# A change to a kernel

A Trainium2 kernel in Tile. Each change is traced through the code before it is run; then its result is given, and at the end why.

## The inputs

From the reference program:

~~~python
D_MODEL = 1024
BATCH = 1
SEQ = 2048
DEPTH = 1
HEAD_DIM = 64
A_HEADS = 6
A_WIDTH = A_HEADS * HEAD_DIM
DILATED_PATTERNS = ((128, 1), (512, 4), (2048, 16))
B_HEADS = 6
B_NOPE = 64
B_ROPE = 32
B_VDIM = 64
Q_RANK = 192
KV_RANK = 128
B_WIDTH = B_HEADS * B_VDIM
ROPE_THETA = 10000.0
QBLOCK = 128
C_GROUPS = 4
C_GROUP_DIM = 64
C_WIDTH = C_GROUPS * C_GROUP_DIM
CHUNK = 128
MIX_WIDTH = A_WIDTH + B_WIDTH + C_WIDTH
D_FF = 4 * D_MODEL
ALPHA = (2 * DEPTH) ** 0.25
BETA = (8 * DEPTH) ** -0.25
EPS = 1e-5
NEG_INF = -1e30
OFF_CQ = 3 * A_WIDTH
OFF_CKV = OFF_CQ + Q_RANK
OFF_KPE = OFF_CKV + KV_RANK
OFF_U = OFF_KPE + B_ROPE
OFF_V = OFF_U + C_WIDTH
P_IN = OFF_V + C_WIDTH
kernel_name = 'hybrid_dilated_mla_sgu_deepnorm_encoder'
_first_inputs = setup_inputs
_narrow_inputs = setup_inputs
~~~

The reference program's inputs, by name, type and shape:

~~~text
x: float32 [1, 2048, 1024]
w_in: float32 [1, 1024, 2016]
q_norm: float32 [1, 192]
w_q_up: float32 [1, 192, 576]
kv_norm: float32 [1, 128]
w_kv_up: float32 [1, 128, 768]
sgu_ln_g: float32 [1, 256]
sgu_ln_b: float32 [1, 256]
sgu_w: float32 [1, 4, 128, 128]
sgu_b: float32 [1, 4, 128]
mix_norm: float32 [1, 1024]
w_out: float32 [1, 1024, 1024]
ln1_g: float32 [1, 1024]
ln1_b: float32 [1, 1024]
w_ff1: float32 [1, 1024, 4096]
b_ff1: float32 [1, 4096]
w_ff2: float32 [1, 4096, 1024]
b_ff2: float32 [1, 1024]
ln2_g: float32 [1, 1024]
ln2_b: float32 [1, 1024]
~~~

## The kernel

This version passes the check below. Parts that the changes do not touch are left out, as marked.

~~~python
import math
from contextlib import ExitStack
import numpy as np
import concourse.bass as bass
import concourse.tile as tile
from concourse import mybir
from concourse._compat import with_exitstack
from concourse.masks import make_identity
F32 = mybir.dt.float32
F32R = mybir.dt.float32r
AF = mybir.ActivationFunctionType
ALU = mybir.AluOpType
AX = mybir.AxisListType
PSUM = bass.MemoryType.PSUM
DRAM = bass.MemoryType.DRAM
S = 2048
DM = 1024
DFF = 4096
P = 128
NH = 6
HD = 64
EPS = 1e-5
ALPHA = 2.0 ** 0.25
TB = 512
NB = S // TB
NT = S // P
KD = DM // P
SLOPES = [float(np.float32(2.0 ** (-8.0 * (i + 1) / NH))) for i in range(NH)]
# ... lines 29 to 35 stand in the diff
G_GAP = 3
G_STEP = 2
# ... lines 38 to 49 stand in the diff
@with_exitstack
def hybrid_layer(ctx: ExitStack, tc: tile.TileContext, a):
    nc = tc.nc
    act, dve, pool, pe, sp = nc.scalar, nc.vector, nc.gpsimd, nc.tensor, nc.sync
    def sbuf(es, name, side="left", bufs=1):
        return es.enter_context(tc.tile_pool(name=name, bufs=bufs, side=side, reuse_waits="tile"))
    cpool = sbuf(ctx, "const")
    sm = sbuf(ctx, "small", bufs=2)
    dpool = ctx.enter_context(tc.tile_pool(name="scratch", bufs=1, space=DRAM))
    ppool = ctx.enter_context(tc.tile_pool(name="psum", bufs=1, space=PSUM))
    BANKS = dict(st=3, mx=4, av=1)
    def bank(kind, nm, shape=(P, TB)):
        return ppool.tile(list(shape), F32, tag=kind, name=nm, bufs=BANKS[kind])
    ident = cpool.tile([P, P], F32, name="ident")
    make_identity(nc, ident)
    ones = cpool.tile([P, 2], F32, name="ones")
    pool.memset(ones, 1.0)
    mhalf = cpool.tile([P, 16], F32, name="mhalf")
    pool.memset(mhalf, -0.5)
    dt_ = lambda shape, nm: dpool.tile(shape, F32, name=nm)
    r_d = [dt_([2, TB], f"r_d{i}") for i in range(NB)]
    qa_d = [[dt_([P, S], f"qa_d{i}{x}") for x in "hl"] for i in range(3)]
    ka_d = [[dt_([P, S], f"ka_d{i}{x}") for x in "hl"] for i in range(3)]
    va_d = dt_([S, NH * HD], "va_d")
    qn_d = [dt_([P, S], f"qn_d{i}") for i in range(3)]
    kn_d = [dt_([P, S], f"kn_d{i}") for i in range(3)]
    qp_d = [dt_([P, S], f"qp_d{i}") for i in range(2)]
    kp_d = dt_([32, S], "kp_d")
    uv_d = [dt_([P, 4, TB], f"uv_d{i}") for i in range(NB)]
    vb_d = dt_([3, P, NT, P], "vb_d")
    y_d = [[dt_([P, TB], f"y_d{i}_{b}") for b in range(NB)] for i in range(8)]
    x1T_d = [dt_([P, KD, S // 2], f"x1T_d{i}") for i in range(2)]
    xb_d = [dt_([TB, DM], f"xb_d{i}") for i in range(NB)]
    hid_d = [[dt_([P, 4, TB], f"hid_d{i}_{j}") for j in range(NB)] for i in range(8)]
    def dma(out, in_):
        sp.dma_start(f(out) if out.dtype == F32R else out, f(in_) if in_.dtype == F32R else in_)
    def put(out, in_):
        act.dma_start(f(out) if out.dtype == F32R else out, f(in_) if in_.dtype == F32R else in_)
    def mm3(ps, wh, wl, xh, xl, first, last, reopen=False):
        pe.matmul(ps, wh, xh, start=first, stop=False, skip_group_check=reopen)
        pe.matmul(ps, wl, xh, start=False, stop=False, skip_group_check=reopen)
        pe.matmul(ps, wh, xl, start=False, stop=last, skip_group_check=reopen)
    def rstd(sp_pool, out, var, n, scale, tag):
        t = sp_pool.tile([P, 16], F32, tag=tag, name=tag)
        dve.tensor_scalar(t[:, :n], var, scale, EPS, ALU.mult, ALU.add)
        pool.tensor_tensor(out, t[:, :n], mhalf[:, :n], op=ALU.pow)
    def bcast(ap, n=P):
        return ap.to_broadcast([n, ap.shape[-1]])
    def load_x(pl, b, eng, bufs=1):
        xs = []
        for k in range(KD):
# ... lines 101 to 104 left out
            act.copy(xh, xr)
            eng.tensor_tensor(xl, xr, f(xh), op=ALU.subtract)
            xs.append((xh, xl))
        return xs
    def load_wf(pl, nm, src, tag, bufs, w=1024, two=False, raw=None):
        wr = (raw or pl).tile([P, 1024], F32, tag="wfr", name=f"wfr{nm}", bufs=2)
        if two:
            dma(wr[0:64, :w], src)
            dma(wr[64:128, :w], src)
# ... lines 114 to 120 left out
    def latent_columns():
        with ExitStack() as es:
# ... lines 123 to 154 left out
            def norm(b, craw):
                cn = [op.tile([P, 3, TB], F32R, tag=f"cn{x}", name=f"cn{x}{b}", bufs=1) for x in "hl"]
                for g, tiles in ((0, (0, 1)), (1, (2,))):
                    rb = op.tile([P, TB], F32, tag="rb", name=f"rb{b}{g}")
# ... lines 159 to 173 left out
            def spill(src, dst, nm):
                st = op.tile([P, TB], F32, tag="st", name=f"sp{nm}", bufs=4)
                act.copy(st, src)
                put(dst, st)
            def rotate(pe_, sw, rows, tb, dst, nm, cs):
                t1 = op.tile([P, TB], F32, tag="st", name=f"rt1{nm}", bufs=4)
                t2 = op.tile([P, TB], F32, tag="st", name=f"rt2{nm}", bufs=4)
# ... lines 181 to 184 left out
            def up_project(b, craw, cn, ws):
                w0, w1, w2 = ws
# ... lines 187 to 190 left out
                kr = op.tile([P, TB], F32, tag="st", name=f"kr{b}", bufs=4)
                dve.tensor_copy(kr[0:32], craw[64:96, 1])
                ks = op.tile([P, TB], F32, tag="st", name=f"ks{b}", bufs=4)
# ... lines 194 to 217 left out
                for t in range(4):
# ... lines 219 to 221 left out
                    st = op.tile([P, TB], F32, tag="st", name=f"spv{b}_{t}", bufs=4)
# ... lines 223 to 225 left out
            def gating_columns(b, xs, i):
# ... lines 227 to 232 left out
                st = op.tile([P, TB], F32, tag="st", name=f"tm{i}_{b}", bufs=4)
                act.copy(st, ps)
                yield
                pt = bank("mx", f"pt{i}_{b}", (P, 4, P))
# ... lines 237 to 241 left out
            ws = [load_wf(wp, "c0", a["wf"][0], "wc", 7)]
# ... lines 243 to 269 left out
    def projection():
        with ExitStack() as es:
# ... lines 272 to 284 left out
                wsr = op.tile([P, 4, P], F32, tag="st", name="wsr")
# ... lines 286 to 288 left out
            def token_major(ps, nm):
                st = op.tile([P, TB], F32, tag="st", name=f"tm{nm}")
                act.copy(st, ps)
                pt = bank("mx", f"pt{nm}", (P, 4, P))
# ... lines 293 to 295 left out
            def gate(b, UV):
                U, V = UV[:, :, 0:256], UV[:, :, 256:512]
# ... lines 298 to 307 left out
                for j in range(4):
                    dve.scalar_tensor_tensor(V[:, j], V[:, j], mv[:, j, 0:1], lng, ALU.subtract, ALU.mult)
                    dve.scalar_tensor_tensor(V[:, j], V[:, j], rv[:, j:j + 1], lnb, ALU.mult, ALU.add)
                    act.copy(vh[:, j], V[:, j])
                    yield
                for j in range(4):
                    pool.tensor_tensor(vl[:, j], V[:, j], f(vh[:, j]), op=ALU.subtract)
                    if j % 2:
                        yield
                for q in range(2):
                    ps = bank("mx", f"psc{b}_{q}", (P, 2, 4, 64))
                    for g2 in range(2):
                        g = 2 * q + g2
                        gs = slice(g * 64, (g + 1) * 64)
                        mm3(ps[:, g2], wsh[:, g], wsl[:, g], vh[:, :, gs], vl[:, :, gs], True, True)
                        dve.scalar_tensor_tensor(U[:, :, gs], ps[:, g2], bs[:, g:g + 1], U[:, :, gs], ALU.add, ALU.mult)
                    yield
                sc = op.tile([P, 4], F32, tag="sc", name=f"sc{b}")
                for j in range(4):
                    jk = op.tile([P, 256], F32, tag="jk", name=f"jk{b}_{j}", bufs=1)
                    dve.tensor_tensor_reduce(jk, U[:, j], U[:, j], 1.0, 0.0, ALU.mult, ALU.add, sc[:, j:j + 1])
                rc = op.tile([P, 4], F32, tag="rc", name=f"rc{b}")
                rstd(op, rc, sc, 4, 1.0 / 256, "rst")
                yield
                for j in range(4):
                    dve.tensor_scalar(U[:, j], U[:, j], rc[:, j:j + 1], None, ALU.mult)
                yield
                for ft in range(2):
                    pt = bank("mx", f"pst{b}_{ft}")
                    for j in range(4):
                        pe.transpose(pt[:, j * P:(j + 1) * P], U[:, j, ft * P:(ft + 1) * P], ident)
                    st = op.tile([P, TB], F32, tag="st", name=f"sty{b}_{ft}")
                    act.copy(st, pt)
                    put(y_d[6 + ft][b], st)
                    yield
            def gates():
                for b in range(NB):
                    UV = up.tile([P, 4, 512], F32, tag="UV", name=f"UV{b}")
                    dma(UV, uv_d[b])
                    for _ in range(G_GAP):
                        yield
                    yield from gate(b, UV)
            side = [gates()]
            def step_side():
                while side:
                    if next(side[0], 1) == 1:
                        side.pop(0)
                    else:
                        return
            for b in range(NB):
                tb = slice(b * TB, (b + 1) * TB)
                xs = load_x(xp, b, dve, 10)
                for i in range(4, 13):
                    w = load_wf(wp, f"{b}_{i}", a["wf"][3 + i], "w", 2)
                    if b == 0 and i == 4:
                        consts()
                    ps = bank("mx", f"psp{b}_{i}")
                    for k in range(KD):
                        kc = slice(k * P, (k + 1) * P)
                        mm3(ps, w[0][:, kc], w[1][:, kc], xs[k][0], xs[k][1], k == 0, k == KD - 1)
                        if k % G_STEP == 0:
                            step_side()
                        if k < KD - 1:
                            yield
                    if i < 10:
# ... lines 373 to 380 stand in the diff
                        hp = i - 10
                        pt = token_major(ps, f"{b}_{i}")
                        va = op.tile([P, 4, P], F32, tag="va", name=f"va{b}_{i}")
                        act.copy(va, pt)
                        dma(va_d[tb, hp * P:(hp + 1) * P].rearrange("(t p) c -> p t c", p=P), va)
                    yield
            while side:
                step_side()
    def latent(done):
        SC = 96.0 ** -0.5
        LAG = LLAG
        es, es0 = ExitStack(), ExitStack()
        qp = sbuf(es, "mq", "right", 3)
        ep = sbuf(es, "me", "right", ME)
        fp = sbuf(es, "mf", "right")
        kp = sbuf(es, "mk1", "right")
        k0 = sbuf(es0, "mk0", "right")
        dp = es.enter_context(tc.tile_pool(name="md", bufs=3, space=DRAM))
        sets = (k0, kp)
        K = [[sets[i].tile([97, S], F32R, name=f"K{x}{i}") for x in "HL"] for i in range(2)]
        VV = {}
        vraw = {}
        def split_k(t, rows, raw, c):
            act.copy(t[0][rows, c], raw[rows])
            dve.tensor_tensor(t[1][rows, c], raw[rows], f(t[0][rows, c]), op=ALU.subtract)
        def load_k(h, b):
            tb = slice(b * TB, (b + 1) * TB)
            raw = qp.tile([96, TB], F32, tag="raw", name=f"kr{h}_{b}", bufs=2)
            dma(raw[0:64], kn_d[h // 2][(h % 2) * 64:(h % 2) * 64 + 64, tb])
            rows = slice(0, 64)
            if h < 2:
                dma(raw[64:96], kp_d[:, tb])
                rows = slice(0, 96)
                if b == 0:
                    pool.memset(f(K[h][0][96:97]), 1.0)
            return lambda: split_k(K[h % 2], rows, raw, tb)
        def load_v(h, c):
            if c == 0:
                VV[h] = sets[h % 2].tile([P, NT, P], F32R, tag="VV", name=f"VV{h}")
            raw = qp.tile([P, 8, 64], F32, tag="vraw", name=f"vraw{h}_{c}", bufs=1)
            t = slice(8 * c, 8 * c + 8)
            dma(raw, vb_d[h // 2][:, t, (h % 2) * 64:(h % 2) * 64 + 64])
            def split():
                act.copy(VV[h][:, t, 0:64], raw)
                pool.tensor_tensor(VV[h][:, t, 64:128], raw, f(VV[h][:, t, 0:64]), op=ALU.subtract)
            return split
        def load_q(h, b):
            tb = slice(b * TB, (b + 1) * TB)
            s = dict(h=h, b=b)
            raw = qp.tile([96, TB], F32, tag="raw", name=f"qr{h}_{b}", bufs=2)
            dma(raw[0:64], qn_d[h // 2][(h % 2) * 64:(h % 2) * 64 + 64, tb])
            dma(raw[64:96], qp_d[h // 4][(h % 4) * 32:(h % 4) * 32 + 32, tb])
            for x in "HL":
                s["Q" + x] = qp.tile([97, TB], F32R, tag=f"Q{x}", name=f"Q{x}{h}_{b}")
            def split():
                act.copy(s["QH"][0:96], raw)
                dve.tensor_tensor(s["QL"][0:96], raw, f(s["QH"][0:96]), op=ALU.subtract)
            s["split"] = split
            s["m16"] = qp.tile([P, 4, 4], F32, tag="m16", name=f"m16{h}_{b}")
            s["c"] = 0
            return s
        def max_to(s, lim):
            kh = K[s["h"] % 2][0]
            while s["c"] < lim:
                c = s["c"]
                qt, kc = c // 4, c % 4
                ps = bank("mx", f"mx{s['h']}_{s['b']}_{c}")
                pe.matmul(ps, s["QH"][0:96, qt * P:(qt + 1) * P], kh[0:96, kc * TB:(kc + 1) * TB], start=True, stop=True)
                dve.tensor_reduce(s["m16"][:, qt, kc:kc + 1], ps, AX.X, ALU.max)
                s["c"] = c + 1
                if c == 15:
                    m4 = qp.tile([P, 4], F32R, tag="m4", name=f"m4{s['h']}_{s['b']}")
                    dve.tensor_reduce(m4, s["m16"], AX.X, ALU.max, negate=True)
                    mr = dp.tile([1, TB], F32, tag="mr", name=f"mr{s['h']}_{s['b']}")
                    dma(mr.rearrange("o (n p) -> (o p) n", p=P), f(m4))
                    dma(f(s["QH"][96:97, :]), mr)
        def score(s, kt):
            h, b = s["h"], s["b"]
            kk = slice(kt * P, (kt + 1) * P)
            kh, kl = K[h % 2]
            nm = f"{h}_{b}_{kt}"
            st = bank("st", f"st{nm}")
            pe.matmul(st, kl[0:96, kk], s["QH"][0:96], start=True, stop=False)
            pe.matmul(st, kh[0:96, kk], s["QL"][0:96], start=False, stop=False)
            pe.matmul(st, kh[0:97, kk], s["QH"][0:97], start=False, stop=True)
            pr = ep.tile([P, TB], F32, tag="pr", name=f"pr{nm}")
            ph = ep.tile([P, TB], F32R, tag="ph", name=f"ph{nm}")
            pl = ep.tile([P, TB], F32R, tag="pl", name=f"pl{nm}")
            act.activation(pr, st, AF.Exp, scale=SC)
            act.activation(ph, st, AF.Exp, scale=SC)
            pool.tensor_tensor(pl, pr, f(ph), op=ALU.subtract)
            if kt == 0:
                s["pr"] = pr
            else:
                if kt == 1:
                    s["ac"] = fp.tile([P, TB], F32, tag="ac", name=f"ac{nm}", bufs=2)
                eng = pool if "dilated" in done and kt % 16 in AC_POOL else dve
                eng.tensor_tensor(s["ac"], s["pr"] if kt == 1 else s["ac"], pr, op=ALU.add)
            return s, kt, ph, pl
        def value(s, kt, ph, pl):
            h, b = s["h"], s["b"]
            if kt == 0:
                s["av"] = bank("av", f"av{h}_{b}")
            pe.matmul(s["av"], VV[h][:, kt], ph, start=(kt == 0), stop=False)
            pe.matmul(s["av"], VV[h][:, kt], pl, start=False, stop=(kt == NT - 1))
            if kt == NT - 1:
                finish(s)
        due = []
        def finish(s):
            h, b = s["h"], s["b"]
            nm = f"{h}_{b}"
            a1 = fp.tile([64, TB], F32, tag="a1", name=f"a1{nm}")
            act.copy(a1, s["av"][64:128])
            y = fp.tile([64, TB], F32, tag="y", name=f"y{nm}", bufs=2)
            dve.tensor_tensor(y, s["av"][0:64], a1, op=ALU.add)
            rc = fp.tile([P, 4], F32, tag="rc", name=f"rc{nm}")
            rb = fp.tile([64, TB], F32, tag="rbc", name=f"rbc{nm}")
            def den():
                dn = bank("mx", f"dn{nm}")
                for j in range(4):
                    pe.matmul(dn[:, j:j + 1], s["ac"][:, j * P:(j + 1) * P], ones[:, 0:1], start=True, stop=True)
                dve.reciprocal(rc, dn[:, 0:4])
                rd = dp.tile([1, TB], F32, tag="rd", name=f"rd{nm}")
                dma(rd.rearrange("o (n p) -> (o p) n", p=P), rc)
                dma(rb, bcast(rd, 64))
            def store():
                pool.tensor_tensor(y, y, rb, op=ALU.mult)
                r0 = (h % 2) * 64
                dma(y_d[3 + h // 2][b][r0:r0 + 64], y)
                done.add((h, b))
            due.append([2, den])
            due.append([6, store])
        def tick():
            for e in due:
                e[0] -= 1
            while due and due[0][0] <= 0:
                due.pop(0)[1]()
# ... lines 518 to 521 left out
        yield
# ... lines 523 to 525 left out
        for b in range(1, NB):
            yield
            ks[b]()
            max_to(ahead[0], 1) if b == 1 else None
            if b == 1:
                ks.append(load_k(0, 3))
                ahead[1] = load_q(*steps[1])
        yield
        ahead[1]["split"]()
        for c in range(2):
            vfn = load_v(0, c)
            max_to(ahead[0], 8 + 8 * c)
            yield
            vfn()
            yield
        queue = []
        for i, (h, b) in enumerate(steps):
            cur = ahead.pop(i)
            nxt = None
            for kt in range(NT):
                if (h, b, kt) == (NH - 1, 0, LAG + 1):
                    es0.close()
                    done.add("keys")
                queue.append(score(cur, kt))
                if i == 0:
                    max_to(ahead[1], min(16, (kt + 1) * 2))
                if kt == 0 and i + 2 < len(steps):
                    nxt = ahead[i + 2] = load_q(*steps[i + 2])
                if kt == 2 and nxt is not None:
                    nxt["split"]()
                if b < 2 and h + 1 < NH:
# ... lines 557 to 561 left out
                        vfn = load_v(h + 1, b)
                    if kt == 15:
                        vfn()
                if nxt is not None and kt >= 3:
                    max_to(nxt, min(16, ((kt - 2) * 16 + 12) // 13))
                if len(queue) > LAG:
                    value(*queue.pop(0))
                tick()
                yield
        for e in queue:
            value(*e)
            tick()
        while due:
            tick()
            yield
        es.close()
    def dilated():
        es = ExitStack()
        qp = sbuf(es, "aq", bufs=2)
        ep = sbuf(es, "ae", bufs=3)
        fp = sbuf(es, "af")
# ... lines 583 to 831 stand in the diff
        es.close()
    def mixers():
        stg = a.get("stages", "cpldof")
        done = set()
        A = latent(done) if "l" in stg else None
        if A is None:
            done.update([(NH - 1, b) for b in range(NB)] + ["keys"])
        fillers = []
        if "p" in stg:
            fillers.append((projection(), RATE_P))
        if "d" in stg:
            fillers.append((dilated(), RATE_D))
        if "o" in stg:
            fillers.append((out_projection(done), RATE_O))
        ffn = feed_forward(done) if "f" in stg else None
        if "o" not in stg:
            done.add("half")
        acc = 0.0
        early = ffn is not None
        while A is not None or fillers:
            if early and A is None and "half" in done:
                next(ffn)
                early = False
            if A is not None and next(A, 1) == 1:
                A = None
            acc = min(acc + (fillers[0][1] if A is not None and fillers else 1.0), 4.0)
            while fillers and acc >= 1.0:
                acc -= 1.0
                if next(fillers[0][0], 1) == 1:
                    fillers.pop(0)
                    done.discard("dilated")
                if fillers and fillers[0][1] == RATE_D:
                    done.add("dilated")
        for _ in ffn or ():
            pass
    def layer_norm(t, sums, g, b, nm, junk, store, eng, stats=None, mul=None):
# ... lines 868 to 871 left out
        def mean():
            if stats is not None:
                dve.bn_aggr(vs, stats)
                dve.tensor_scalar(nm_, vs[:, 0:1], -1.0, 0.0, ALU.mult, ALU.add)
                return
            dve.tensor_scalar(nm_, sums[:, 0:1], sums[:, 1:2], -1.0 / DM, ALU.add, ALU.mult)
            for n in range(2):
                act.activation(junk(f"lj{nm}{n}"), t[n], AF.Square, bias=nm_, accum_out=vs[:, n:n + 1])
        def scale():
            if stats is not None:
                rstd(sm, r, vs[:, 1:2], 1, 1.0, "lrs")
            else:
                v = sm.tile([P, 1], F32, tag="lw", name=f"lw{nm}")
                dve.tensor_tensor(v, vs[:, 0:1], vs[:, 1:2], op=ALU.add)
                rstd(sm, r, v, 1, 1.0 / DM, "lrs")
            dve.tensor_tensor(nr, nm_, r, op=ALU.mult)
        def apply():
            dve.scalar_tensor_tensor(t[0], t[0], nm_, g[0], ALU.add, ALU.mult)
            act.activation(t[1], t[1], AF.Identity, bias=nr, scale=r)
            dve.scalar_tensor_tensor(t[0], t[0], r, b[0], ALU.mult, ALU.add)
            (mul or pool).tensor_tensor(t[1], t[1], g[1], op=ALU.mult)
            eng.tensor_tensor(t[1], t[1], b[1], op=ALU.add)
            store()
        return [mean, scale, apply]
    def out_projection(done):
        OB = 256
# ... lines 898 to 900 left out
        hp = sbuf(es, "oh")
        yp = sbuf(es, "oy")
        wp = sbuf(es, "ow")
        dp = es.enter_context(tc.tile_pool(name="od", bufs=2, space=DRAM))
        mix = yp.tile([P, 8], F32, name="mix")
        dma(mix, a["mixT"])
        def page(pl, tag, nm, bufs, dt=F32, w=TB):
# ... lines 908 to 910 left out
        def rows(src, nm):
# ... lines 912 to 928 left out
        def raws(ob):
            b, c0 = ob // 2, (ob % 2) * OB
# ... lines 931 to 948 left out
            rd = dp.tile([2, OB], F32, tag="rd", name=f"ord{ob}")
            rb = page(yp, "rb", f"orb{ob}", 2)
# ... lines 951 to 954 left out
        def operand(ob, k):
            yr, rb, ys = blocks[ob]
# ... lines 957 to 964 left out
        due = []
        def tick():
            for e in due:
                e[0] -= 1
            while due and due[0][0] <= 0:
                due.pop(0)[1]()
        def store(ob, t, xt):
            row = ob * OB + t * P
            for q in range(2):
                pt = bank("mx", f"pt{row}_{q}")
                for j in range(4):
                    pe.transpose(pt[:, j * P:(j + 1) * P], xt[q][:, j * P:(j + 1) * P], ident)
                st = ht(f"xT{row}_{q}")
                act.copy(st, pt)
                r0 = row % 1024
                dma(x1T_d[row // 1024][:, 4 * q:4 * q + 4, r0:r0 + P], st.rearrange("p (k c) -> p k c", c=P))
            for n in range(2):
                dve.scalar_tensor_tensor(xt[n], xt[n], ALPHA, bff2[n], ALU.mult, ALU.add)
                dma(xb_d[row // TB][row % TB:row % TB + P, n * TB:(n + 1) * TB], xt[n])
            if row + P == S // 2:
                done.add("half")
# ... lines 986 to 1008 left out
        for ob in range(NO):
# ... lines 1010 to 1014 left out
            for t in range(2):
                row = ob * OB + t * P
                xt = []
                sums = sm.tile([P, 2], F32, tag="sums", name=f"sums{row}", bufs=4)
# ... lines 1019 to 1044 left out
    def feed_forward(done):
        with ExitStack() as es:
            pr = sbuf(es, "fr", "right")
# ... lines 1048 to 1052 left out
            def parts(kind, raw, nm, eng):
# ... lines 1054 to 1057 left out
            def combine(kind, x, y, op, nm, eng):
                t = page(kind, nm)
                eng.tensor_tensor(t, x, y, op=op)
                return t
# ... lines 1062 to 1120 left out
            def hidden_round(hf, c, big, bf1):
                nm = f"{hf}_{c}"
                A, acc = {}, {}
                W, prep = left(A, "wc", f"W{nm}", (2, 4))
# ... lines 1125 to 1139 left out
                bias = [bf1[:, 2 * c + j:2 * c + j + 1] for j in range(2)]
                def store(j, b, u):
                    ft = 2 * c + j
                    dma(hid_d[ft // 4][2 * hf + b][:, ft % 4], u)
# ... lines 1144 to 1175 left out
            def second_rounds():
                acc, late, gb = {}, [], {}
# ... lines 1178 to 1183 left out
            def second_round(c, g, big, acc, late, gb):
# ... lines 1185 to 1187 left out
                H, prep = left(A, "wc", f"H{nm}", (3, 7, 2, 4), {2: "ht", 4: "ht"})
# ... lines 1189 to 1203 left out
                def load():
# ... lines 1205 to 1207 left out
                    if g == 0:
                        for k, b in ((0, 0), (0, 1), (1, 1), (1, 0)):
                            r0 = (4 * c + 2 * k) * P
# ... lines 1211 to 1216 left out
                def run(p, bk):
                    for i in range(2):
# ... lines 1219 to 1238 left out
                                sums[m] = sm.tile([P, 2], F32, tag="sums", name=f"fs{m}", bufs=4)
                            dve.scalar_tensor_tensor(t, ps, 1.0, t, ALU.mult, ALU.add, accum_out=sums[m][:, n:n + 1])
                        if p == ((3 if j == 0 else 4) if end and g == 3 else 2 if j == 0 else 4):
                            def store(m=m):
                                for n in range(2):
                                    dma(a["out"][m * P:(m + 1) * P, n * TB:(n + 1) * TB], acc[m, n])
# ... lines 1245 to 1288 left out
        for t, src in s(locals()):
# ... lines 1290 to 1295 left out
        for t, dst in s(locals()):
# ... lines 1297 to 1316 left out
    inv = np.float32(10000.0) ** (-np.arange(0, 32, 2, dtype=np.float32) / np.float32(32))
    ang = (np.arange(S, dtype=np.float32)[:, None] * inv[None, :]).astype(np.float64)
    co, si = np.cos(ang).astype(np.float32).T, np.sin(ang).astype(np.float32).T
    off = np.abs(np.arange(256)[None, :] - 64 - np.arange(P)[:, None]).astype(np.float32)
    off = np.where(off <= 64, off, np.float32(BIG)).astype(np.float32)
    row = lambda k: n[k].reshape(1, -1)
# ... lines 1323 to 1328 left out
        w1=c(n["w_ff1"][0].reshape(KD, P, DFF // P, P).transpose(2, 1, 0, 3).reshape(DFF // P, P, KD * P)), b_ff1T=c(n["b_ff1"][0].reshape(DFF // P, P).T),
# ... lines 1330 to 1345 left out
~~~

## The check

Each version is built for the chip and then run in the instruction-level simulator with its race detector on. The run must end, and the outputs must be finite and agree with the reference within bounds. A version can fail by a data race, a semaphore race, a deadlock, NaN or inf, wrong values, a read of memory that it has not written, or a refusal by the build. The simulator fills memory that was never written with NaN and refuses most reads of bytes that still belong to an earlier tile. Tile gives a tile its slot at its first write; tiles of one tag take their slots in the order in which the code first writes them, while other ready work may be reordered; a deadlock over slots is found when the kernel is built. The race detector takes semaphore waits and drains, with what follows from them, as order. Queue order serves between TensorE's matmuls and transposes, except in the row-tile case below; on another engine it does not order a compute instruction's write after an earlier compute instruction's read, whatever the distance. It also counts as data races, when nothing orders them, two engines on one PSUM bank and 32-partition quadrant, reads included; two matmuls from different row tiles of one tiling mode into one bank and quadrant; and two Pool instructions in which different Q7 cores both read or both write the same 16 partitions, the cores being counted from each operand's start partition. A wait on an engine's compute instruction covers its earlier compute instructions. Most reads of SBUF or PSUM bytes last written under another tensor's name are refused, padding included.

## Change 1, to the kernel above

~~~diff
--- before.py
+++ after.py
@@ -29,7 +29,6 @@
 DILS = (1, 4, 16)
 BIG = 1e30
 OFFX = 60
-RB = 2
 ME = 3
 LLAG = 3
 U_STEP = 2
@@ -38,12 +37,16 @@
 RATE_P = 2.0
 RATE_D = 0.8
 RATE_O = 2.5
-D_WAIT = 14
-D_LAG = 2
-D_GAP = 0
-D_PREP = 0
-D_MAX = 4
-D_MRATE = 1.9
+D_WAIT = 2
+D_L1 = 1
+D_L2 = 2
+D_TT = 3
+D_PT = 2
+D_BT = "mx"
+D_CP = (1, 3)
+D_EV = ()
+D_BACK = 8
+D_NEXT = 9
 AC_POOL = ()
 def f(ap):
     return ap.bitcast(F32)
@@ -373,8 +376,12 @@
                         d = qa_d[i - 4] if i < 7 else ka_d[i - 7]
                         sh = op.tile([P, TB], F32R, tag="sh", name=f"sh{i}_{b}")
                         sl = op.tile([P, TB], F32R, tag="sl", name=f"sl{i}_{b}")
-                        act.copy(sh, ps)
-                        dve.tensor_tensor(sl, ps, f(sh), op=ALU.subtract)
+                        if i < 7:
+                            act.activation(sh, ps, AF.Copy, scale=-0.125)
+                            dve.scalar_tensor_tensor(sl, ps, -0.125, f(sh), ALU.mult, ALU.subtract)
+                        else:
+                            act.copy(sh, ps)
+                            dve.tensor_tensor(sl, ps, f(sh), op=ALU.subtract)
                         dma(d[0][:, tb], sh)
                         dma(d[1][:, tb], sl)
                     else:
@@ -583,249 +590,244 @@
         dp = es.enter_context(tc.tile_pool(name="ad", bufs=2, space=DRAM))
         D = fp.tile([P, 256], F32, name="D")
         dma(D, a["dist"])
-        KB = fp.tile([65, S], F32R, name="KB")
-        pool.memset(f(KB[64:65]), 1.0)
+        def tok(ap, d, r, i0, n):
+            if d == 1:
+                return ap[:, i0:i0 + n]
+            return ap[:, r + i0 * d:r + (i0 + n - 1) * d + 1:d]
+        units = []
+        last = S // P - 1
+        for n in list(range(1, last, 2)) + [last]:
+            units.append((0, [(0, n), (0, (n + 1) % (last + 1))]))
+        for r in range(4):
+            units += [(1, [(r, 1), (r, 2)]), (1, [(r, 3), (r, 0)])]
+        for r in range(0, 16, 4):
+            units.append((2, [(r + i, 0) for i in range(4)]))
+        NU = len(units)
+        GROUP = 8
+        def window(p, r, n):
+            L = S // DILS[p]
+            w0, w1 = max(0, n * P - 64), min(L, n * P + 192)
+            return w0, w1 - w0, w0 - (n * P - 64)
+        plan, groups = [], []
+        for p, tl in units:
+            if not groups or len(groups[-1][1]) == GROUP or groups[-1][0] != p:
+                groups.append((p, []))
+            c, out = 0, []
+            for r, n in tl:
+                win = window(p, r, n)
+                out.append((r, n, c, win))
+                groups[-1][1].append((r, n))
+                c += win[1]
+            plan.append((p, out, c, len(groups) - 1))
+        lastu = {e[3]: u for u, e in enumerate(plan)}
+        def slot(p, g, r, n):
+            if p == 0:
+                ns = sorted(t[1] for t in groups[g][1])
+                return ns.index(n)
+            if p == 1:
+                return 2 * n + r % 2
+            return r % 8
         def prep(h):
             hp, o = h // 2, (h % 2) * 64
             rows = slice(o, o + 64)
-            s = dict(h=h)
-            QA = qp.tile([P, S], F32R, tag="QA", name=f"QA{h}")
-            QB = qp.tile([65, S], F32R, tag="QB", name=f"QB{h}")
-            KA = qp.tile([P, S], F32R, tag="KA", name=f"KA{h}")
-            s.update(QA=QA, QB=QB, KA=KA, KB=KB, V=[], bias=[])
+            s = dict(h=h, V={}, bias={})
+            QA = s["QA"] = qp.tile([P, S], F32R, tag="QA", name=f"QA{h}")
+            KA = s["KA"] = qp.tile([P, S], F32R, tag="KA", name=f"KA{h}")
+            QL = s["QL"] = qp.tile([64, S], F32R, tag="QL", name=f"QL{h}")
             def load(c):
                 cs_ = slice(c * 1024, (c + 1) * 1024)
                 dma(QA[0:64, cs_], qa_d[hp][0][rows, cs_])
                 dma(KA[0:64, cs_], ka_d[hp][0][rows, cs_])
                 dma(QA[64:128, cs_], qa_d[hp][0][rows, cs_])
                 dma(KA[64:128, cs_], ka_d[hp][1][rows, cs_])
-                dma(QB[0:64, cs_], qa_d[hp][1][rows, cs_])
+                dma(QL[:, cs_], qa_d[hp][1][rows, cs_])
             s["parts"] = [lambda: load(0), lambda: load(1)]
-            def rest():
-                for p, d in enumerate(DILS):
-                    bt = qp.tile([P, 256], F32, tag=f"bias{p}", name=f"bias{h}_{p}")
-                    act.activation(bt, D, AF.Copy, scale=-8.0 * SLOPES[h] * d)
-                    s["bias"].append(bt)
-            s["parts"].insert(0, rest)
-            def values(p):
-                d = DILS[p]
-                v = qp.tile([P, d, NT // d, 66], F32, tag=f"v{p}", name=f"v{h}_{p}", bufs=1)
-                src = va_d[:, h * HD:(h + 1) * HD].rearrange("(n p r) c -> p r n c", r=d, p=P)
-                pool.memset(v[:, :, :, 64:65], 1.0)
-                for r in range(d if d == 4 else 1):
-                    if d == 16:
-                        dma(v[:, :, 0, 0:64], src[:, :, 0])
-                    else:
-                        dma(v[:, r, :, 0:64], src[:, r])
-                s["V"].append(v.rearrange("p r n c -> p (r n) c")[:, :, 0:65])
-            s["values"] = values
-            s["mc"] = qp.tile([P, 3, 16], F32, tag="mc", name=f"mc{h}")
-            s["u"] = 0
             return s
-        def tok(ap, d, r, i0, n):
-            if d == 1:
-                return ap[:, i0:i0 + n]
-            return ap[:, r + i0 * d:r + (i0 + n - 1) * d + 1:d]
-        def tiles(p):
-            d = DILS[p]
-            L = S // d
-            out = []
+        def values(s, p):
+            h, d = s["h"], DILS[p]
+            bt = s["bias"][p] = fp.tile([P, 256], F32, tag=f"bias{p}", name=f"bias{h}_{p}")
+            act.activation(bt, D, AF.Copy, scale=SLOPES[h] * d)
+            v = s["V"][p] = fp.tile([P, d, NT // d, HD], F32, tag=f"v{p}", name=f"v{h}_{p}")
+            src = va_d[:, h * HD:(h + 1) * HD]
+            if p == 2:
+                dma(v[:, :, 0], src.rearrange("(p r) c -> p r c", r=d))
+                return
+            e = 64 * d
+            mid = src[e:S - e].rearrange("(m p r) c -> p r m c", r=d, p=P)
             for r in range(d):
-                for n in range(L // P):
-                    w0, w1 = max(0, n * P - 64), min(L, n * P + 192)
-                    out.append((r, n, w0, w1 - w0, w0 - (n * P - 64)))
-            return out
-        units = []
-        for p in range(3):
-            ts_ = tiles(p)
-            g = 4 if p == 2 else 2
-            for u in range(0, len(ts_), g):
-                units.append((p, ts_[u:u + g], u))
-        NU = len(units)
-        def max_to(s, lim):
-            while s["u"] < lim:
-                u = s["u"]
-                p, tl, base = units[u]
-                d = DILS[p]
-                ps = bank("mx", f"amx{s['h']}_{u}")
-                pitch = TB // len(tl)
-                for j, (r, n, w0, w, o) in enumerate(tl):
-                    pe.matmul(ps[:, j * pitch:j * pitch + w], tok(s["QA"][0:64], d, r, n * P, P),
-                              tok(s["KA"][0:64], d, r, w0, w), start=True, stop=True)
-                for j, (r, n, w0, w, o) in enumerate(tl):
-                    col = {0: n, 1: n * 4 + r, 2: r}[p]
-                    jk = ep.tile([P, 256], F32, tag="jk", name=f"jk{s['h']}_{u}_{j}", bufs=1)
-                    dve.tensor_tensor_reduce(jk[:, :w], ps[:, j * pitch:j * pitch + w], s["bias"][p][:, o:o + w],
-                                             1.0, -3e38, ALU.add, ALU.max, s["mc"][:, p, col:col + 1])
-                s["u"] = u + 1
-                if s["u"] == NU:
-                    max_done(s)
-        def max_done(s):
+                dma(v[:, r, 1:], mid[:, r])
+            dma(v[64:128, :, 0], src[0:e].rearrange("(p r) c -> p r c", r=d))
+            dma(v[0:64, :, 0], src[S - e:S].rearrange("(p r) c -> p r c", r=d))
+        def score(s, u):
+            p, tl, width, g = plan[u]
+            d, h = DILS[p], s["h"]
+            nm = f"{h}_{u}"
+            if g not in s["o"]:
+                if p < 2:
+                    s["o"][g] = ep.tile([P, GROUP, 66], F32, tag="o", name=f"ao{h}_{g}")
+                else:
+                    if "C" not in s:
+                        collect(s)
+                    s["o"][g] = s["C"][:, 2, GROUP * (g % 2):GROUP * (g % 2) + GROUP]
+            o = s["o"][g]
+            st = bank("st", f"ast{nm}")
+            for r, n, c, (w0, w, off) in tl:
+                q = tok(s["QA"], d, r, n * P, P)
+                ql = tok(s["QL"], d, r, n * P, P)
+                pe.matmul(st[:, c:c + w], q, tok(s["KA"], d, r, w0, w), start=True, stop=False)
+                pe.matmul(st[:, c:c + w], ql, tok(s["KA"][0:64], d, r, w0, w), start=False, stop=True)
+            tt = ep.tile([P, TB], F32, tag="tt", name=f"tt{nm}", bufs=D_TT)
+            for r, n, c, (w0, w, off) in tl:
+                k = slot(p, g, r, n)
+                dve.tensor_tensor_reduce(tt[:, c:c + w], st[:, c:c + w], s["bias"][p][:, off:off + w],
+                                         1.0, 3e38, ALU.add, ALU.min, o[:, k, 64:65])
+            for r, n, c, (w0, w, off) in tl:
+                k = slot(p, g, r, n)
+                act.activation(tt[:, c:c + w], tt[:, c:c + w], AF.Exp, scale=-1.0, bias=o[:, k, 64:65], accum_out=o[:, k, 65:66])
+            return tt
+        def turn(s, u, tt):
+            p, tl, width, g = plan[u]
+            nm = f"{s['h']}_{u}"
+            ps = bank(D_BT, f"atp{nm}")
+            for c in range(0, width, P):
+                pe.transpose(ps[:, c:c + P], tt[:, c:c + P], ident)
+            pt = ep.tile([P, TB], F32, tag="pt", name=f"apt{nm}", bufs=D_PT)
+            if u % 4 in D_CP:
+                dve.tensor_copy(pt[:, :width], ps[:, :width])
+            else:
+                act.copy(pt[:, :width], ps[:, :width])
+            return pt
+        def value(s, u, pt):
+            p, tl, width, g = plan[u]
             h = s["h"]
-            md = dp.tile([3, S], F32, tag="md", name=f"md{h}")
-            dma(md[0:1].rearrange("o (n p) -> (o p) n", p=P), s["mc"][:, 0])
-            dma(md[1:2].rearrange("o (n p r) -> (o p) n r", p=P, r=4), s["mc"][:, 1].rearrange("p (n r) -> p n r", r=4))
-            dma(md[2:3].rearrange("o (p r) -> (o p) r", p=P), s["mc"][:, 2])
-            m3 = qp.tile([P, 3, 16], F32, tag="m3", name=f"m3{h}")
-            dma(m3, md.rearrange("t (p r) -> p t r", p=P))
-            mm = qp.tile([P, 16], F32R, tag="mm", name=f"mm{h}")
-            def row():
-                dve.tensor_reduce(mm, m3.rearrange("p t r -> p r t"), AX.X, ALU.max, negate=True)
-                mr = dp.tile([1, S], F32, tag="mr", name=f"amr{h}")
-                dma(mr.rearrange("o (p r) -> (o p) r", p=P), f(mm))
-                dma(f(s["QB"][64:65, :]), mr)
-            due.append([2, row])
+            if g not in s["av"]:
+                s["av"][g] = bank("mx", f"aav{h}_{g}", (P, GROUP, HD))
+            av = s["av"][g]
+            v = s["V"][p]
+            for j, (r, n, c, (w0, w, off)) in enumerate(tl):
+                k = slot(p, g, r, n)
+                if p == 2:
+                    pe.matmul(av[:, k], pt[:, c:c + P], v[:, r, 0], start=True, stop=True)
+                    continue
+                if w == 256:
+                    parts = [(slice(0, P), c, n), (slice(0, P), c + P, n + 1)]
+                elif j == 0:
+                    parts = [(slice(0, P), 0, n), (slice(0, 64), P, 0)]
+                else:
+                    parts = [(slice(64, P), P, 0), (slice(0, P), 2 * P, 1)]
+                for i, (rows, cc, m) in enumerate(parts):
+                    pe.matmul(av[:, k], pt[rows, cc:cc + P], v[rows, r, m], start=i == 0, stop=i == 1)
+            if lastu[g] != u:
+                return
+            o = s["o"][g]
+            if g % 2 in D_EV:
+                dve.tensor_copy(o[:, :, 0:HD], av)
+            else:
+                act.copy(o[:, :, 0:HD], av)
+            if p == 0:
+                ns = sorted(t[1] for t in groups[g][1])
+                dst = s["od"][0].rearrange("(n p) c -> p n c", p=P)
+                k = 0
+                while k < GROUP:
+                    e = k + 1
+                    while e < GROUP and ns[e] == ns[e - 1] + 1:
+                        e += 1
+                    dma(dst[:, ns[k]:ns[k] + e - k], o[:, k:e])
+                    k = e
+            elif p == 1:
+                r0 = min(t[0] for t in groups[g][1])
+                dst = s["od"][1].rearrange("(n p r) c -> p n r c", p=P, r=4)
+                dma(dst[:, :, r0:r0 + 2], o.rearrange("p (n r) c -> p n r c", r=2))
+                if r0 == 2:
+                    due.append([1, lambda: fetch(s)])
+            elif u == NU - 1:
+                combine(s)
+        def collect(s):
+            s["C"] = fp.tile([P, 3, 16, 66], F32, tag="C", name=f"aC{s['h']}")
+        def fetch(s):
+            if "C" not in s:
+                collect(s)
+            for p in range(2):
+                dma(s["C"][:, p], s["od"][p].rearrange("(p r) c -> p r c", r=16))
         due = []
         def tick():
             for e in due:
                 e[0] -= 1
             while due and due[0][0] <= 0:
                 due.pop(0)[1]()
-        def av_parts(p, tl):
-            out = []
-            for j, (r, n, w0, w, o) in enumerate(tl):
-                if p == 0:
-                    a0 = w0
-                    while a0 < w0 + w:
-                        bk = (a0 + 64) // TB
-                        a1 = min(w0 + w, (bk + 1) * TB - 64)
-                        out.append((bk, a0 - (bk * TB - 64), j, a0 - w0, a1 - a0))
-                        a0 = a1
-                elif p == 1:
-                    out.append((r, w0, j, 0, w))
-                else:
-                    out.append((r // 4, (r % 4) * P, j, 0, w))
-            return out
-        sched = []
-        for u, (p, tl, base) in enumerate(units):
-            for part in av_parts(p, tl):
-                sched.append((u, p) + part)
-        first, last = {}, {}
-        for i, e in enumerate(sched):
-            first.setdefault((e[1], e[2]), i)
-            last[(e[1], e[2])] = i
-        def score(s, u):
-            p, tl, base = units[u]
-            d = DILS[p]
-            h = s["h"]
-            pitch = TB // len(tl)
-            nm = f"{h}_{u}"
-            st = bank("st", f"ast{nm}")
-            for j, (r, n, w0, w, o) in enumerate(tl):
-                cs_ = slice(j * pitch, j * pitch + w)
-                pe.matmul(st[:, cs_], tok(s["KA"], d, r, n * P, P), tok(s["QA"], d, r, w0, w), start=True, stop=False)
-                pe.matmul(st[:, cs_], tok(s["KB"], d, r, n * P, P), tok(s["QB"], d, r, w0, w), start=False, stop=True)
-            tt = ep.tile([P, TB], F32, tag="tt", name=f"tt{nm}", bufs=2)
-            pr = ep.tile([P, TB], F32, tag="pr", name=f"apr{nm}", bufs=D_LAG + 1)
-            b = s["bias"][p]
-            ws = [e[3] for e in tl]
-            if p == 2:
-                rng = [(0, TB)]
-                dve.tensor_tensor(tt.rearrange("p (j w) -> p j w", w=P), st.rearrange("p (j w) -> p j w", w=P),
-                                  b[:, None, 64:192].to_broadcast([P, 4, P]), op=ALU.add)
-            elif ws == [256, 256]:
-                rng = [(0, TB)]
-                dve.tensor_tensor(tt.rearrange("p (j w) -> p j w", w=256), st.rearrange("p (j w) -> p j w", w=256),
-                                  b[:, None, :].to_broadcast([P, 2, 256]), op=ALU.add)
-            else:
-                rng = []
-                for j, (r, n, w0, w, o) in enumerate(tl):
-                    rng.append((j * pitch, j * pitch + w))
-                    dve.tensor_tensor(tt[:, j * pitch:j * pitch + w], st[:, j * pitch:j * pitch + w], b[:, o:o + w], op=ALU.add)
-                if ws[0] == 256:
-                    rng = [(0, pitch + ws[1])]
-            for x0, x1 in rng:
-                act.activation(pr[:, x0:x1], tt[:, x0:x1], AF.Exp, scale=0.125)
-            return pr
-        def value(s, u, pr):
-            h = s["h"]
-            for i, (uu, p, bk, c0, j, x0, w) in enumerate(sched):
-                if uu != u:
-                    continue
-                key = (p, bk)
-                pitch = TB // len(units[u][1])
-                if first[key] == i:
-                    s[key] = bank("mx", f"aav{h}_{p}_{bk}", (66, TB))
-                pe.matmul(s[key][0:65, c0:c0 + w], s["V"][p][:, units[u][2] + j], pr[:, j * pitch + x0:j * pitch + x0 + w],
-                          start=(first[key] == i), stop=(last[key] == i), skip_group_check=True)
-                if last[key] == i:
-                    src, acc = s[key], s["acc"]
-                    if p == 0:
-                        t0 = max(0, bk * TB - 64)
-                        t1 = min(S, bk * TB + 448)
-                        act.copy(acc[:, t0:t1], src[0:65, t0 - (bk * TB - 64):t1 - (bk * TB - 64)])
-                        continue
-                    if p == 1:
-                        dst = tok(acc, 4, bk, 0, 512)
-                        src = src[0:65]
-                    else:
-                        dst = acc.rearrange("p (i r) -> p r i", r=16)[:, 4 * bk:4 * bk + 4, :]
-                        src = src[0:65].rearrange("p (r i) -> p r i", r=4)
-                    dve.tensor_tensor(dst, src, dst, op=ALU.add)
-        def finish(s):
-            h, acc = s["h"], s["acc"]
-            dd = dp.tile([1, S], F32, tag="dd", name=f"dd{h}")
-            dma(dd, acc[64:65, :])
-            dc = fp.tile([P, 16], F32, tag="dc", name=f"dc{h}")
-            dma(dc, dd.rearrange("o (p r) -> (o p) r", p=P))
-            rc = fp.tile([P, 16], F32, tag="rc", name=f"arc{h}")
-            rd = dp.tile([1, S], F32, tag="rd", name=f"ard{h}")
-            def inv():
-                dve.reciprocal(rc, dc)
-                dma(rd.rearrange("o (p r) -> (o p) r", p=P), rc)
-            def store(q):
-                rb = ep.tile([64, TB], F32, tag="rb", name=f"arb{h}_{q}", bufs=RB)
-                qs = slice(q * TB, (q + 1) * TB)
-                dma(rb, bcast(rd[:, qs], 64))
-                dve.tensor_tensor(acc[0:64, qs], acc[0:64, qs], rb, op=ALU.mult)
+        out = {}
+        def combine(s):
+            h, C = s["h"], s["C"]
+            M = fp.tile([P, 16], F32, tag="M", name=f"aM{h}")
+            W = fp.tile([P, 3, 16], F32, tag="W", name=f"aW{h}")
+            E = fp.tile([P, 3, 16], F32, tag="E", name=f"aE{h}")
+            R = fp.tile([P, 16], F32, tag="R", name=f"aR{h}")
+            Y = fp.tile([P, 16, HD], F32, tag="Y", name=f"aY{h}")
+            over = lambda t: t.rearrange("p t r -> p r t")
+            three = lambda t: t[:, None, :].to_broadcast([P, 3, 16])
+            def weights():
+                nm = C[:, :, :, 64]
+                dve.tensor_reduce(M, over(nm), AX.X, ALU.min)
+                dve.tensor_tensor(W, three(M), nm, op=ALU.subtract)
+                act.activation(W, W, AF.Exp)
+                dve.tensor_tensor(E, W, C[:, :, :, 65], op=ALU.mult)
+                dve.tensor_reduce(R, over(E), AX.X, ALU.add)
+                dve.reciprocal(R, R)
+                dve.tensor_tensor(W, W, three(R), op=ALU.mult)
+            def scale(p):
+                pool.tensor_tensor(C[:, p, :, 0:HD], C[:, p, :, 0:HD], W[:, p, :].unsqueeze(2).to_broadcast([P, 16, HD]), op=ALU.mult)
+            def add(o, x, y):
+                pool.tensor_tensor(o, x, y, op=ALU.add)
+            def back(g):
+                if h % 2 == 0 and g == 0:
+                    out["yt"] = fp.tile([P, S], F32, tag="yt", name=f"ayt{h}")
+                ps = bank("mx", f"ay{h}_{g}", (P, 4, P))
+                y2 = Y.rearrange("p (r two) c -> p r (two c)", two=2)
+                for i in range(4):
+                    pe.transpose(ps[:, i], y2[:, 4 * g + i], ident)
                 r0 = (h % 2) * 64
-                dma(y_d[h // 2][q][r0:r0 + 64], acc[0:64, qs])
-            due.append([2, inv])
-            for q in range(4):
-                due.append([4 + q, lambda q=q: store(q)])
-        cur = prep(0)
-        for e in cur["parts"]:
+                dst = out["yt"][r0:r0 + 64].rearrange("p (i r) -> p r i", r=16)
+                for x in range(2):
+                    act.copy(dst[:, 8 * g + x:8 * g + 8:2], ps[64 * x:64 * x + 64])
+                if h % 2 and g:
+                    for b in range(NB):
+                        dma(y_d[h // 2][b], out["yt"][:, b * TB:(b + 1) * TB])
+            half = lambda p: C[:, p, :, 0:HD]
+            due.extend([[1, weights], [2, lambda: scale(0)], [2, lambda: scale(1)], [3, lambda: add(half(0), half(0), half(1))],
+                        [4, lambda: scale(2)], [4, lambda: add(Y, half(0), half(2))], [D_BACK, lambda: back(0)], [D_BACK + 1, lambda: back(1)]])
+        heads = {0: prep(0)}
+        for e in heads[0]["parts"]:
             e()
             yield
-        for u in range(0, NU, 2):
-            max_to(cur, u + 2)
+        heads[0]["parts"] = []
+        for _ in range(D_WAIT):
             yield
-        for _ in range(D_WAIT):
+        seq = [(h, u) for h in range(NH) for u in range(NU)]
+        turned, valued = [], []
+        for i in range(len(seq) + D_L2):
+            if i < len(seq):
+                h, u = seq[i]
+                s = heads[h]
+                if u == 0:
+                    s.update(o={}, av={}, od=[dp.tile([S, 66], F32, tag=f"od{p}", name=f"aod{h}_{p}") for p in range(2)])
+                    if h == 0:
+                        values(s, 0)
+                if u in (0, 8):
+                    values(s, u // 8 + 1)
+                if u == D_NEXT and h + 1 < NH:
+                    heads[h + 1] = prep(h + 1)
+                if u > D_NEXT and h + 1 < NH and heads[h + 1]["parts"]:
+                    heads[h + 1]["parts"].pop(0)()
+                if u == 16 and h + 1 < NH:
+                    values(heads[h + 1], 0)
+                turned.append((s, u, score(s, u)))
+            if i >= D_L1 and turned:
+                s, u, t = turned.pop(0)
+                valued.append((s, u, turn(s, u, t)))
+            if i >= D_L2 and valued:
+                value(*valued.pop(0))
             tick()
             yield
-        for h in range(NH):
-            nxt = None
-            for c in range(2):
-                dma(KB[0:64, c * 1024:(c + 1) * 1024], cur["KA"][0:64, c * 1024:(c + 1) * 1024])
-            if h:
-                for _ in range(D_GAP):
-                    tick()
-                    yield
-            cur["acc"] = fp.tile([65, S], F32, tag="acc", name=f"acc{h}", bufs=2)
-            pend = []
-            for u in range(NU):
-                p = units[u][0]
-                if len(cur["V"]) <= p:
-                    cur["values"](p)
-                if u == D_PREP and h + 1 < NH:
-                    nxt = prep(h + 1)
-                pend.append((u, score(cur, u)))
-                if nxt is not None:
-                    if nxt["parts"]:
-                        nxt["parts"].pop(0)()
-                    elif u >= D_MAX:
-                        max_to(nxt, min(NU, int((u - D_MAX + 1) * D_MRATE)))
-                if len(pend) > D_LAG:
-                    e = pend.pop(0)
-                    value(cur, *e)
-                tick()
-                yield
-            for e in pend:
-                value(cur, *e)
-            if nxt is not None:
-                max_to(nxt, NU)
-            finish(cur)
-            cur = nxt
         while due:
             tick()
             yield
~~~

### Trace

1. The hunks, in order.
 - Constants: `RB` and the old `D_*` values go; `D_L1=1`, `D_L2=2`, `D_TT=3`, `D_PT=2`, `D_BT="mx"`, `D_CP`, `D_EV`, `D_BACK=8`, `D_NEXT=9` come.
 - `projection`: query columns (i < 7) are scaled by -0.125 while being split into `sh` and `sl`; keys are unchanged.
 - `dilated`, set-up and loads: `units`, `plan`, `slot`, `prep` (`QA`, `KA`, `QL`), and `values` (`v0..v2`, `bias0..2`, now in `fp`).
 - `dilated`, compute: `score` (queries on partitions, bank tag `st`), `turn` (PE transposes, tag `mx`), `value` (bank `aav`, tag `mx`), `collect`/`fetch`/`combine` (`C`, `M`, `W`, `E`, `R`, `Y`, `yt`).
 - `dilated`, main loop: new pipeline lags. `KB`, `QB`, `acc` and the max pass go.

2. Projection. `act.activation(sh, ps, AF.Copy, scale=-0.125)` writes hi(-q/8), and `dve.scalar_tensor_tensor(sl, ps, -0.125, f(sh), ALU.mult, ALU.subtract)` writes the remainder. Both engines read one bank; is that a conflict? `sl` reads `sh`, so the DVE read follows the ACT read through a data dependency. Closed.

3. Units by hand. `range(1, 15, 2)` gives 1, 3, ..., 13, then 15 is appended: 8 units for p=0. The first is tiles 1 and 2, each w=256, so c=0 and 256, width 512. The last is tiles 15 and 0: tile 15 has w0=1856, w=192; tile 0 has w0=0, w=192, off=64; width 384. For p=1, L=512: each r gives (r,1),(r,2) at 256+256 and (r,3),(r,0) at 192+192, 8 units. For p=2, L=128: four tiles of 128, off=64, 4 units. NU=20. Groups of 8 tiles: g0 and g1 for p=0, g2 and g3 for p=1, g4 and g5 for p=2. Every width is a multiple of 128 and fits one bank.

4. Sign and mask. Is the softmax turned over correctly? st is -q·k/8; the bias `SLOPES[h] * d` times D is positive, and the masked value stays near 1e30·0.4·16, finite. `ALU.add, ALU.min` from 3e38 gives the row's minimum in `o[:, k, 64:65]`; `Exp` with scale -1 and that bias gives exp(min - x), at most 1, with its sum in column 65. `KA` rows 64:128 hold the low key half against a second copy of the high query half, and `QL` against `KA[0:64]` adds the third product. The values are right.

5. Slots and writers. p=0, g1 sorts to [0, 9..15], so the runs are stored as 0 and 9..15. p=1 slots are 2n + r%2, matching `"p (n r) c"`. p=2 uses r%8 inside `C[:, 2, 8*(g%2):...]`. Columns 0:64 of `o` come from the `av` copy, 64 and 65 from `score`, so all 66 columns reach `od` before `fetch` reads it. `v[64:128, :, 0]` holds the first 64·d tokens, `v[0:64, :, 0]` the last 64·d, and `mid` the blocks m = 1 and up; all of `v` is written. No unwritten read.

6. Slot reuse with one buffer. `values(heads[h+1], 0)` at u=16 rewrites `v0`, last read by `value` of unit 7 at u=9. `v1` is rewritten at the next head's u=0, after p=1 ended at u=17. `C` is first written at u=16, while the previous head's `back(1)` runs about ten ticks after `combine` (at the next head's u=1), near u=10. No cyclic wait appears.

7. Space. `QA`, `KA`, `QL` replace `QA`, `QB`, `KA` at the same 8 KiB, two buffers each. `fp` loses `KB` (8 KiB) and two `acc` (16 KiB), and gains `C` (12.4 KiB), `Y` (4), `yt` (8), `v` (12, previously in `qp`) and bias (3, previously 6). The total shrinks.

8. Accumulation flags. In `value` each slot k gets start on its first matmul and an accumulating second directly after it. Does another slot's start clear bits of an open group? Groups run one after another in code: both parts of j=0, then both parts of j=1. In `score` likewise. Closed.

9. Row tiles in `value`, the last p=0 unit, u=7. j=0 (tile 15, c=0, w=192) takes `parts = [(slice(0, P), 0, n), (slice(0, 64), P, 0)]`. j=1 (tile 0, c=192) takes `parts = [(slice(64, P), P, 0), (slice(0, P), 2 * P, 1)]`. The PE order is:
 - rows 0:128 into `av[:, 7]`, start;
 - rows 0:64 (`pt[0:64, 128:256]`, `v[0:64, 0, 0]`) into `av[:, 7]`, accumulate;
 - rows 64:128 (`pt[64:128, 128:256]`, `v[64:128, 0, 0]`) into `av[:, 0]`, start;
 - rows 0:128 into `av[:, 0]`.
The data are right: transposed block 1 holds tile 15's last 64 keys in rows 0:64 and tile 0's first 64 in rows 64:128.

10. Does anything order the second and third of these? Their operands start at partitions 0 and 64 with 64 rows each, so they are two row tiles of one 64-row tiling mode. The Trainium skill's tensor engine page ties the row tile to the operands' start partition and says that matmuls on distinct row groups run concurrently. `aav` has shape (P, 8, 64), 2 KiB per partition: one bank, and both matmuls write all 128 partitions, hence all four quadrants. The PSUM page states that different row tiles may not access one bank at the same time, that software must keep them apart, and that such pairs into one bank and quadrant raise the collision error. Disjoint columns (slots 7 and 0) do not help.

11. Could a wait lie between them? Both read the same `pt` and `v`, already awaited by the earlier matmuls, and nothing by another engine stands between them in code. Tile gives two TensorE instructions only queue order, which does not serve across row tiles. The full-row matmuls stand before and after the pair, not between. The same pair recurs for each (r,3),(r,0) unit of p=1 and in every head. The suspicion holds.

12. Other new PE work. `QL` matmuls use rows 0:64 only, between full-row ones, in bank `st`; no row-64 matmul writes there. Transposes use 128 rows. `back` copies from `ps[64x:64x+64]` follow their transposes. The Pool operations in `combine` start at partition 0 throughout. No further fault.

13. Weighing. Shapes, values, slots and space hold. The pair in step 10 is present on every schedule that keeps code order, with no semaphore between the two. The forecast is a data race on the `aav` bank between two row tiles, first met at head 0, unit 7.

Verdict before the run: it fails with a data race (chance of passing: 8 in 100).

### Result

The version failed with a data race.

~~~text
PsumBankConflict: PSUM bank conflict (core 0): PE WRITE(aav0_1_7004) and the earlier PE WRITE(aav0_1_7004) both use PSUM bank 2, partitions 0-31, and nothing orders them: the earlier instruction is PE instruction #3048 and engine PE is only synchronized with PE instructions through #3029. PSUM collision: two Tensor Engine matmuls from different row tiles (stationary operands at SBUF partitions 0 and 64, tiling mode 64x128) write the same PSUM bank quadrant (partitions 0-127 and 0-127) without ordering. The PE array runs different row tiles of one tiling mode concurrently; on trn2 this is NRT error 1004 (PSUM_COLLISION) at 4 or more fp32 columns per matmul and silently wrong sums at 1-2 columns.
Prior Instruction I-7149 :  PE Matmult wait:S[DMAHW4_49]>=800 out=[dt.float32@aav0_1_7004_set+448:[[512, 128], [1, 64]]] in=[dt.float32@v0_0_6703_set:[[1024, 64], [1, 64]], dt.float32@apt0_7_7081_set+128:[[512, 64], [1, 128]]] start_tensor_calc=False stop_tensor_calc=True tile_size=(64, 128) tile_position=(0, 0) 
Current Instruction I-7150 :  PE Matmult wait:S[DMAHW3_49]>=800 out=[dt.float32@aav0_1_7004_set:[[512, 128], [1, 64]]] in=[dt.float32@v0_0_6703_set+65536:[[1024, 64], [1, 64]], dt.float32@apt0_7_7081_set+32896:[[512, 64], [1, 128]]] start_tensor_calc=True stop_tensor_calc=False tile_size=(64, 128) tile_position=(64, 0) 
~~~

## Trying a fix

Step 10 found this fault. I-7149 is tile 15's `slice(0, 64)` matmul into slot 7 (+448), and I-7150 is tile 0's `slice(64, P)` matmul into slot 0. They lie at row positions 0 and 64, both in bank 2, and PE is synchronized only through #3029.

~~~diff
--- before.py
+++ after.py
@@ -648,5 +648,6 @@
             bt = s["bias"][p] = fp.tile([P, 256], F32, tag=f"bias{p}", name=f"bias{h}_{p}")
             act.activation(bt, D, AF.Copy, scale=SLOPES[h] * d)
-            v = s["V"][p] = fp.tile([P, d, NT // d, HD], F32, tag=f"v{p}", name=f"v{h}_{p}")
+            nb = NT // d
+            v = s["V"][p] = fp.tile([P, d, nb + 1 if p < 2 else nb, HD], F32, tag=f"v{p}", name=f"v{h}_{p}")
             src = va_d[:, h * HD:(h + 1) * HD]
             if p == 2:
@@ -654,8 +655,10 @@
                 return
             e = 64 * d
+            pool.memset(v[:, :, 0], 0.0)
+            pool.memset(v[:, :, nb], 0.0)
             mid = src[e:S - e].rearrange("(m p r) c -> p r m c", r=d, p=P)
             for r in range(d):
-                dma(v[:, r, 1:], mid[:, r])
-            dma(v[64:128, :, 0], src[0:e].rearrange("(p r) c -> p r c", r=d))
+                dma(v[:, r, 1:nb], mid[:, r])
+            dma(v[64:128, :, nb], src[0:e].rearrange("(p r) c -> p r c", r=d))
             dma(v[0:64, :, 0], src[S - e:S].rearrange("(p r) c -> p r c", r=d))
         def score(s, u):
@@ -713,7 +716,7 @@
                     parts = [(slice(0, P), c, n), (slice(0, P), c + P, n + 1)]
                 elif j == 0:
-                    parts = [(slice(0, P), 0, n), (slice(0, 64), P, 0)]
+                    parts = [(slice(0, P), 0, n), (slice(0, P), P, 0)]
                 else:
-                    parts = [(slice(64, P), P, 0), (slice(0, P), 2 * P, 1)]
+                    parts = [(slice(0, P), P, NT // DILS[p]), (slice(0, P), 2 * P, 1)]
                 for i, (rows, cc, m) in enumerate(parts):
                     pe.matmul(av[:, k], pt[rows, cc:cc + P], v[rows, r, m], start=i == 0, stop=i == 1)
~~~

Every `value` matmul now contracts all 128 rows, so no two row tiles meet in `aav`. The unwanted half of the shared block meets zeros in `v` and adds nothing, since the exponentials are finite. The extra blocks take 256 bytes for p=0 and 1 KiB for p=1 per partition. Both memsets start at partition 0, before the DMAs that overwrite half of each block. The remaining risk is a second fault hidden behind the first or a changed Pool schedule. Chance of passing: 75 in 100.

The patched version passed the check.

The run confirms the cure in the simulator; the patched version was not run on a chip. With all 128 rows contracted in every `value` matmul, no half-row tile is left in `aav`, so the fault is removed and not merely ordered. The price is 1.25 KiB more per partition, two Pool memsets for each of p=0 and p=1 in every head, and products with zeros. The change's design stays.

## Why change 1 failed

The rule comes from the Trainium skill's PSUM page: different row tiles may not access one PSUM bank at the same time, and software must order them. Before the change, `value` contracted all 128 partitions of `pr` in each matmul, so it had no half-row tiles.

A chip would be harmed: the PSUM page measured error 1004 at 4 or more fp32 columns, and these have 64. This kernel there: not run.

The trace in hindsight. The forecast was right. Steps 9 and 10 decided it, and step 13's head 0, unit 7 is where the run stopped.

Step 11 is false in "already awaited by the earlier matmuls". Block 0 of `v` is first read here, its halves come from separate DMAs, and each matmul carries its own wait, `S[DMAHW4_49]>=800` and `S[DMAHW3_49]>=800`. Those order loads, not the pair, so its conclusion stands.

Step 8 is false for p=2 in "an accumulating second directly after it": there `value` issues one matmul per slot with `start=True, stop=True`. No group is left open, so its conclusion stands.

The first run settles the doubt whether a wait lies between the two, and the pass of the patched version shows no second fault behind the first. No deciding step rested on left-out lines; step 4 takes `a["dist"]` to be the printed `off`, and the line that binds it is left out.

To carry over. When a change splits a contraction over partitions, check whether matmuls from different row tiles of one tiling mode write one PSUM bank and quadrant with nothing to order them; disjoint columns and waits on their loads do not by themselves order them.
